# A change to a kernel

A Trainium2 kernel in raw Bass. Each change is traced through the code before it is run; then its result is given, and at the end why.

## The inputs

From the reference program:

~~~python
D_MODEL = 2048
BATCH = 1
SEQ = 512
DEPTH = 1
GRID_W = 64
CTX_LEN = 256
MLA_HEADS = 8
MLA_NOPE = 128
MLA_ROPE = 64
MLA_V = 128
Q_LORA = 512
KV_LORA = 256
ROPE_THETA = 10000.0
Q_BLOCK = 128
ML_HEADS = 4
ML_QK = 128
ML_V = 256
ML_INNER = ML_HEADS * ML_V
ML_CONV = 3
CHUNK = 64
N_GATES = 4 * ML_HEADS
D_FF = 5632
FFN_CONV = 3
MIX_WIDTH = MLA_HEADS * MLA_V + ML_INNER
OFF_CKV = Q_LORA
OFF_KR = Q_LORA + KV_LORA
OFF_U = OFF_KR + MLA_ROPE
OFF_V = OFF_U + ML_INNER
OFF_O = OFF_V + ML_INNER
OFF_G = OFF_O + ML_INNER
IN_COLS = OFF_G + N_GATES
ALPHA = (2.0 * DEPTH) ** 0.25
BETA = (8.0 * DEPTH) ** -0.25
EPS = 1e-6
N_MOD = 6
kernel_name = "hybrid_mla_mlstm_convffn_dit"
~~~

The reference program's inputs, by name, type and shape:

~~~text
x: float32 [1, 512, 2048]
c: float32 [1, 2048]
ctx: float32 [1, 256, 2048]
c_ctx: float32 [2048]
w_ada: float32 [1, 2048, 12288]
b_ada: float32 [1, 12288]
w_in: float32 [1, 2048, 3920]
g_q: float32 [1, 512]
w_uq: float32 [1, 512, 1536]
g_kv: float32 [1, 256]
w_ukv: float32 [1, 256, 2048]
ml_conv_w: float32 [1, 3, 1024]
ml_conv_b: float32 [1, 1024]
w_mq: float32 [1, 4, 256, 128]
w_mk: float32 [1, 4, 256, 128]
b_gate: float32 [1, 16]
g_hn: float32 [1, 4, 256]
w_out: float32 [1, 2048, 2048]
ln1_g: float32 [1, 2048]
ln1_b: float32 [1, 2048]
w_up: float32 [1, 2048, 11264]
ffn_conv_w: float32 [1, 3, 5632]
ffn_conv_b: float32 [1, 5632]
w_down: float32 [1, 5632, 2048]
ln2_g: float32 [1, 2048]
ln2_b: float32 [1, 2048]
~~~

## The kernel

This version passes the check below. Parts that the changes do not touch are left out, as marked.

~~~python
from contextlib import ExitStack
import numpy as np
import concourse.bass as bass
from concourse import mybir
F32 = mybir.dt.float32
F32R = mybir.dt.float32r
ALU = mybir.AluOpType
ACT = mybir.ActivationFunctionType
AX = mybir.AxisListType
P = 128
D = 2048
KT = D // P
LAT = 512
CTX = 256
TOK = CTX + LAT
GRID_W = 64
HEADS = 8
NOPE = 128
ROPE = 64
VD = 128
QD = NOPE + ROPE
Q_LORA = 512
KV_LORA = 256
QK = 4
KVK = 2
ML_HEADS = 4
# ... lines 27 to 39 left out
TB = TOK // P
LB = LAT // P
CB = CTX // P
ALPHA = 2.0 ** 0.25
EPS = 1e-6
ATT_SCALE = float(QD) ** -0.5
# ... lines 46 to 48 left out
V_GQ = 96
V_GKV = 100
# ... lines 51 to 58 left out
C_SWAP = 0
C_KDUP = 128
C_KSWAP = 256
C_COS = 384
C_SIN = C_COS + LAT
# ... lines 64 to 88 left out
    return c, np.eye(P, dtype=np.float32)
# ... lines 90 to 93 left out
        self.eng, self.sem, self.n = eng, sem, 0
    def at(self, value):
        self.n = value
    def after(self, ins):
        ins.then_inc(self.sem, 1)
        self.n = self.n + 1
        self.eng.wait_ge(self.sem, self.n)
# ... lines 101 to 112 left out
def load_and_modulate(nc, io, sb, sem, psum):
    ident, ones, vecs, cT, modT = sb["ident"], sb["ones"], sb["vecs"], sb["cT"], sb["modT"]
    ps = psum["all"]
# ... lines 116 to 125 left out
    w_in = [sem(f"a_w_in{s}") for s in range(4)]
    zeroed = sem("a_zeroed")
    silu_done = sem("a_silu_done")
    turned = sem("a_turned")
    turned_kept = sem("a_turned_kept")
# ... lines 131 to 139 left out
    def rows(ap):
        return ap.rearrange("(r p) -> r p", p=P)
    block = nc.Block()
    with block as block:
        @block.sync
        def _(sp):
# ... lines 146 to 163 left out
            for b in range(TB):
                src = io["ctx"][0, b * P:(b + 1) * P, :] if b < CB else io["x"][0, (b - CB) * P:(b - CB + 1) * P, :]
# ... lines 166 to 186 left out
        def _(dve):
            own = Chain(dve, dve_own)
# ... lines 189 to 196 left out
            for b in range(2):
                last = nc.vector.tensor_tensor(modT[:, :, b], mt[:, :, b], vecs[:, V_ADA:V_ADA + 32], ALU.add)
# ... lines 199 to 248 left out
def project_in(nc, io, sb, sem, psum):
    vecs, cT, ones = sb["vecs"], sb["cT"], sb["ones"]
    ps = psum["all"]
    hT_hi, hT_lo, zq, zkv, krg = sb["hT_hi"], sb["hT_lo"], sb["zq"], sb["zkv"], sb["krg"]
    scratch = io["scratch"]
    def at(name, shape, dtype, kb):
        return nc.alloc_sbuf_tensor_at(name, shape, dtype, offset=SB0 + int(kb * KB))
# ... lines 256 to 285 left out
    v_sent = sb["v_sent"]
# ... lines 287 to 302 left out
    def krg_parts():
        both = [(64, 64 + ROPE, kr_raw[:, :, :])]
        for d in range(2):
            for g in range(2):
                c0 = (2 * d + g) * ML_HEADS
# ... lines 308 to 312 left out
    with block as block:
        @block.sync
        def _(sp):
# ... lines 316 to 318 left out
            def fetch(n, col, half, it=0):
                s = (n - 2) % 4
                sp.dma_start(raw[:, s, :].rearrange("p (k m) -> p k m", m=P),
                             wv[:, 8 * half:8 * half + 8, bass.ds(col, P)]).then_inc(raw_in[s], 16)
# ... lines 323 to 345 left out
        def _(act):
# ... lines 347 to 401 left out
            for c in range(2):
                for s in range(8):
# ... lines 404 to 408 left out
                    elif (c, s) == (0, 3):
                        act.wait_ge(sum_ready, 1)
                        nc.scalar.activation(rms[:, 0:LAT], ps[:, 0, :], ACT.Sqrt, bias=sb["eps"][:],
                                             scale=1.0 / Q_LORA).then_inc(root_ready, 1)
                    elif (c, s) == (0, 4):
                        nc.scalar.activation(sq[:, 0:KVK, :], zkv[:], ACT.Square).then_inc(sq_ready, 1)
                    elif (c, s) == (0, 6):
                        act.wait_ge(sum_ready, 2)
                        nc.scalar.activation(rms[:, LAT:], ps[:, 0:2, :].rearrange("p a b -> p (a b)")[:, 0:TOK],
                                             ACT.Sqrt, bias=sb["eps"][:], scale=1.0 / KV_LORA).then_inc(root_ready, 1)
                act.wait_ge(half_done, V0 + 8 * c + 8)
                for t in range(TB):
                    e = (TB * c + t) % 4
                    if TB * c + t >= 4:
                        act.wait_ge(v_sent[e], 16 * ((TB * c + t) // 4))
                    nc.scalar.activation(v_out[:, e, :], ps[:, 2 + t, :], ACT.Copy).then_inc(v_ready, 1)
                    act.wait_ge(v_ready, 6 * c + t + 1)
                    act.dma_start(scratch["v"][t, :, 512 * c:512 * (c + 1)], v_out[:, e, :]).then_inc(v_sent[e], 16)
        @block.vector
        def _(dve):
            dve.wait_ge(hi_ready, 2)
            for a, b, src in krg_parts():
                last = nc.vector.tensor_tensor(w_lo_full[:, :, a:b], src, w_hi_full[:, :, a:b].bitcast(F32), ALU.subtract)
            last.then_inc(lo_ready, 2)
            lo_part(dve, Q0)
            own = Chain(dve, dve_own)
# ... lines 435 to 441 left out
            def convolve(i, e):
# ... lines 443 to 452 left out
                for src, dst, n in parts:
                    last = nc.vector.scalar_tensor_tensor(dst[:, 1:n], src[:, 0:n - 1], w(0), dst[:, 1:n],
                                                          ALU.mult, ALU.add)
                own.after(last)
                for src, dst, n in parts:
                    last = nc.vector.scalar_tensor_tensor(dst[:, 0:n - 1], src[:, 1:n], w(2), dst[:, 0:n - 1],
# ... lines 459 to 464 left out
            for n in range(V0, N - 1):
                lo_part(dve, n + 1)
                if n in (V0 + 4, V0 + 7):
                    r, z, nk, v, cols = [(0, zq, QK, V_GQ, slice(0, LAT)), (1, zkv, KVK, V_GKV, slice(LAT, LAT + TOK))][n == V0 + 7]
                    dve.wait_ge(root_ready, r + 1)
                    norm.after(nc.vector.reciprocal(rms[:, cols], rms[:, cols]))
                    for k in range(nk):
                        last = nc.vector.scalar_tensor_tensor(z[:, k, :], z[:, k, :], vecs[:, v + k:v + k + 1],
# ... lines 473 to 475 left out
        def _(pe):
            def chunk(n, it, lat, ctx, w_step=None):
                for half in range(2):
                    pe.wait_ge(lo_ready, 4 * it + n + half + 1)
                    for k in range(8):
                        kt = 8 * half + k
                        for p, (w, h) in enumerate([(w_hi, hT_hi), (w_hi, hT_lo), (w_lo, hT_hi)]):
                            first, last = kt == 0 and p == 0, kt == KT - 1 and p == 2
# ... lines 484 to 493 left out
            for e in range(2):
                pe.wait_ge(psum_kept, QK + e)
# ... lines 496 to 533 left out
ADA_COLS = 1024
def sum_ada(nc, io, sb, sem, pool, parts):
    cT = sb["cT"]
    tag = f"ada{parts[0]}"
    def at(name, shape, kb):
        return nc.alloc_sbuf_tensor_at(f"{tag}_{name}", shape, F32, offset=SB0 + int(kb * KB))
# ... lines 540 to 542 left out
    w_in = [sem(f"{tag}_w_in{s}") for s in range(4)]
# ... lines 544 to 546 left out
    own = Chain(pool, own_sem)
    def fetch(part, k):
        c0 = 2 * D + part * ADA_COLS
        pool.dma_start(w[:, k % 4, :], wv[:, k, c0:c0 + ADA_COLS] if isinstance(part, int) else
                       wv[:, k, bass.ds(c0, ADA_COLS)]).then_inc(w_in[k % 4], 16)
    with pool.Fori(0, len(parts)) as i:
        part = i + parts[0]
        own.at((2 * KT - 1) * i)
        for k in range(3):
            fetch(part, k)
        pool.wait_ge(sent, 16 * i)
        for k in range(KT):
            pool.wait_ge(w_in[k % 4], 64 * i + 16 * (k // 4 + 1))
            out = acc[:] if k == 0 else prod[:, k % 2, :]
            own.after(nc.gpsimd.tensor_tensor(out, w[:, k % 4, :], cT[:, k:k + 1].to_broadcast([P, ADA_COLS]), ALU.mult))
            if k + 3 < KT:
                fetch(part, k + 3)
            if k:
                own.after(nc.gpsimd.tensor_tensor(acc[:], acc[:], prod[:, k % 2, :], ALU.add))
        pool.dma_start(io["scratch"]["ada"][bass.ds(part, 1)].rearrange("a p m -> p a m"), acc[:]).then_inc(sent, 16)
    pool.wait_ge(sent, 16 * len(parts))
class GateRows:
    def __init__(self, nc):
        def at(name, shape, kb):
            return nc.alloc_sbuf_tensor_at(name, shape, F32, offset=SB0 + int(kb * KB))
        H = ML_HEADS
        self.arow = at("gr_arow", [H, 2, TOK], 38)
# ... lines 574 to 580 stand in the diff
        self.f = self.gate[:].rearrange("h (d g) t -> h g d t", g=2)[:, 1]
def gate_scans(nc, dve, own, rows, step, arow_ready, erow_ready):
    gate, soft, runs, arow, mrow, erow, init = rows.gate, rows.soft, rows.runs, rows.arow, rows.mrow, rows.erow, rows.init
    ctx, lat = slice(0, CTX), slice(CTX, TOK)
    def back(x):
        return x[:, ::-1]
    order = [(back, lambda x: x), (lambda x: x, back)]
    if step == 0:
        own.after(nc.vector.scalar_tensor_tensor(rows.f, rows.f, 0.0, soft[:], ALU.min, ALU.subtract))
        for d in range(2):
            for part, turn in zip((ctx, lat), order[d]):
                x = turn(gate[:, 2 * d + 1, part])
                last = nc.vector.tensor_tensor_scan(turn(runs[:, d, part]), x, x, 0.0, ALU.add, ALU.bypass)
        own.after(last)
    elif step == 1:
        for d in range(2):
            i_row = gate[:, 2 * d, :]
            nc.vector.tensor_tensor(arow[:, d, lat], i_row[:, lat], runs[:, d, lat], ALU.subtract)
            if d == 0:
                nc.vector.tensor_tensor(arow[:, d, 0:CTX - 1], i_row[:, 0:CTX - 1], runs[:, d, 1:CTX], ALU.add)
                last = nc.vector.tensor_copy(arow[:, d, CTX - 1:CTX], i_row[:, CTX - 1:CTX])
            else:
                nc.vector.tensor_tensor(arow[:, d, 1:CTX], i_row[:, 1:CTX], runs[:, d, 0:CTX - 1], ALU.add)
                last = nc.vector.tensor_copy(arow[:, d, 0:1], i_row[:, 0:1])
        last.then_inc(arow_ready, 1)
        dve.wait_ge(arow_ready, 1)
        own.after(nc.vector.tensor_reduce(init[:, :, 0:1], arow[:, :, ctx], AX.X, ALU.max))
        for d, t in [(0, 0), (1, CTX - 1)]:
            last = nc.vector.tensor_tensor(init[:, d, 1:2], init[:, d, 0:1], runs[:, d, t:t + 1], ALU.max)
        own.after(last)
    else:
        for d in range(2):
            turn = order[d][1]
            x = turn(arow[:, d, lat])
            last = nc.vector.tensor_tensor_scan(turn(mrow[:, d, :]), x, x, init[:, d, 1:2], ALU.max, ALU.max)
        own.after(last)
        own.after(nc.vector.tensor_tensor(erow[:], mrow[:], runs[:, :, lat], ALU.add))
        nc.vector.tensor_scalar(erow[:], erow[:], -1.0, EXP_MAX, ALU.mult, ALU.min)
        nc.vector.tensor_scalar(mrow[:], mrow[:], -1.0, None, ALU.mult).then_inc(erow_ready, 1)
def matrix_memory(nc, io, sb, sem, psum):
    vecs, ident = sb["vecs"], sb["ident"]
    ps = psum["all"]
    yT, rows = sb["yT"], sb["rows"]
    scratch = io["scratch"]
    def at(name, shape, kb):
        return nc.alloc_sbuf_tensor_at(name, shape, F32, offset=SB0 + int(kb * KB))
    H = ML_HEADS
    arow, mrow, erow = rows.arow, rows.mrow, rows.erow
    mask = at("d_mask", [P, 2, P], 21)
    negmb = at("d_negmb", [P, H, 2, LAT], 5)
    cols = at("d_cols", [P, 2, TB + LB, H], 207)
# ... lines 632 to 639 left out
    probT = at("d_probT", [P, 2, TB, LAT], 88)
# ... lines 641 to 662 left out
    prob_ready = sem("d_prob_ready")
# ... lines 664 to 674 left out
    modR, ones = sb["modR"], sb["ones"]
# ... lines 676 to 678 left out
    with block as block:
        @block.sync
        def _(sp):
# ... lines 682 to 696 left out
            for e in range(4):
                sp.wait_ge(sb["v_sent"][e], 16 * 2 * TB // 4)
# ... lines 699 to 711 left out
            sp.wait_ge(prob_ready, 2 * H)
# ... lines 713 to 715 left out
        def _(pool):
            sem.clear_last(pool)
            nc.gpsimd.memset(v1[:, :, :, ML_V:ML_V + 1], 1.0).then_inc(ones_ready, 1)
            sum_ada(nc, io, sb, sem, pool, range(7, 8))
        @block.scalar
        def _(act):
            def keep_spread(n):
                act.wait_ge(spread, n + 1)
                nc.scalar.activation(negmb[:, n // 2, n % 2, :], ps[:, 6 + n % 2, :], ACT.Copy).then_inc(spread_kept, 1)
            def keep_front(h):
# ... lines 726 to 728 left out
                nc.scalar.activation(kT[:, CTX:TOK], ps[:, 1, :], ACT.Copy).then_inc(qk_kept, 1)
                for b in range(TB):
                    act.wait_ge(s_done, TB * h + b + 1)
                    if b == 0 and h >= 2:
                        act.wait_ge(prob_ready, 2 * (h - 1))
                    nc.scalar.activation(sT[:, h % 2, b, :], ps[:, b % 4, :], ACT.Copy).then_inc(s_kept, 1)
# ... lines 735 to 742 left out
            def root(h):
                act.wait_ge(var_ready, h + 1)
                nc.scalar.activation(rstd[:, h % 2, :], mv[:, h % 2, :, 1], ACT.Sqrt, bias=sb["eps"][:]).then_inc(root_ready, 1)
# ... lines 746 to 759 left out
        def _(dve):
            own = Chain(dve, dve_own)
# ... lines 762 to 771 left out
            def weights(h, d):
# ... lines 773 to 777 left out
                for j in range(LB):
                    a, c = span(d, j)
                    last = nc.vector.tensor_tensor(probT[:, d, CB + j, a:c], decay[:, d, CB + j, a:c],
                                                   sT[:, h % 2, CB + j, a:c], ALU.mult)
                own.after(last)
                for j in range(LB):
                    x = probT[:, d, CB + j, j * P:(j + 1) * P]
                    last = nc.vector.tensor_tensor(x, x, mask[:, d, :], ALU.mult)
                last.then_inc(prob_ready, 1)
            def divide(h, d):
                if d == 0 and h >= 2:
                    dve.wait_ge(y_turned, 2 * (h - 1))
                for t in range(LB):
                    src = ps[:, 4 + t % 2, :]
# ... lines 792 to 798 left out
                    if d == 0:
                        nc.vector.tensor_scalar(out, src[:, 0:ML_V], inv, None, ALU.mult).then_inc(num_kept, 1)
                    else:
                        nc.vector.scalar_tensor_tensor(out, src[:, 0:ML_V], inv, out, ALU.mult, ALU.add).then_inc(num_kept, 1)
# ... lines 803 to 825 left out
            nc.vector.tensor_copy(cols[:].rearrange("p a b c -> p (a b c)"), ps[:, 5, 0:2 * (TB + LB) * H]).then_inc(cols_ready, 1)
# ... lines 827 to 848 left out
        def _(pe):
# ... lines 850 to 855 left out
            def front(h):
                pe.wait_ge(qk_in[h % 2], 48 * (h // 2 + 1))
                if h:
                    pe.wait_ge(s_kept, TB * h)
# ... lines 860 to 866 left out
                for b in range(TB):
                    if b >= 4:
                        pe.wait_ge(s_kept, TB * h + b - 3)
                    nc.tensor.matmul(ps[:, b % 4, :], kT[:, b * P:(b + 1) * P], qT[:], start=True,
                                     stop=True).then_inc(s_done, 1)
            def back(h):
                pe.wait_ge(v_in[h % 2], 16 * (h // 2 + 1))
                for d in range(2):
                    pe.wait_ge(prob_ready, 2 * h + d + 1)
# ... lines 876 to 884 left out
            def turn(h):
                pe.wait_ge(normed, h + 1)
                for e in range(2):
                    if h:
                        pe.wait_ge(y_kept, 2 * h + e - 1)
                    for t in range(LB):
                        mm = nc.tensor.transpose(ps[:, 6 + e, t * P:(t + 1) * P], hid[:, h % 2, t, e * P:(e + 1) * P], ident[:])
                    mm.then_inc(y_turned, 1)
            for d in range(2):
                for b in range(TB + LB):
                    src = arow[:, d, b * P:(b + 1) * P] if b < TB else erow[:, d, (b - TB) * P:(b - TB + 1) * P]
                    c0 = (d * (TB + LB) + b) * H
                    mm = nc.tensor.transpose(ps[:, 5, c0:c0 + H], src, ident[0:H, 0:H])
# ... lines 898 to 907 left out
            for h in range(1, H + 2):
# ... lines 909 to 912 left out
                if h >= 2:
                    turn(h - 2)
                if h == H:
                    pe.wait_ge(ada_in, 16)
                    for c in range(2 * KT):
                        mm = nc.tensor.matmul(ps[:, 3, c:c + 1], ada[:, c // 8, c % 8 * P:(c % 8 + 1) * P], ones[:, 0:1],
                                              start=True, stop=True)
                    mm.then_inc(ada_summed, 1)
class FirstLoadsC:
    def __init__(self, nc, stack):
        def at(name, shape, kb):
            return nc.alloc_sbuf_tensor_at(name, shape, F32, offset=SB0 + int(kb * KB))
        self.wq = [at(f"c_wq{s}", [P, QK, 2 * QD], kb) for s, kb in enumerate((150, 54))]
        self.wkv = [at(f"c_wkv{s}", [P, KVK, 4 * P], kb) for s, kb in enumerate((156, 60))]
        self.cst = at("c_cst", [P, C_MASKF], 173)
        self.cst_in = stack.enter_context(nc.semaphore("c_cst_in"))
        self.w_in = [stack.enter_context(nc.semaphore(f"c_w_in{s}")) for s in range(2)]
    def fetch(self, sp, io, pair, s):
        uq = io["w_uq"][0].rearrange("(k p) m -> p k m", p=P)
        ukv = io["w_ukv"][0].rearrange("(k p) m -> p k m", p=P)
        for e in range(2):
            c0 = pair * 2 * QD + e * QD
            sp.dma_start(self.wq[s][:, :, e * NOPE:(e + 1) * NOPE], uq[:, :, bass.ds(c0, NOPE)]).then_inc(self.w_in[s], 16)
            sp.dma_start(self.wq[s][:, :, 2 * NOPE + e * ROPE:2 * NOPE + (e + 1) * ROPE],
                         uq[:, :, bass.ds(c0 + NOPE, ROPE)]).then_inc(self.w_in[s], 16)
        sp.dma_start(self.wkv[s][:], ukv[:, :, bass.ds(pair * 4 * P, 4 * P)]).then_inc(self.w_in[s], 16)
    def fetch_first(self, sp, io):
# ... lines 940 to 968 stand in the diff
    exp_ready = sem("c_exp_ready")
# ... lines 970 to 977 stand in the diff
    soft_own = sem("c_soft_own")
    soft_ready = sem("c_soft_ready")
    arow_ready = sem("c_arow_ready")
    erow_ready = sem("c_erow_ready")
# ... lines 982 to 987 stand in the diff
    block = nc.Block()
    with block as block:
        @block.sync
        def _(sp):
            first_c.fetch(sp, io, 1, 1)
            H = ML_HEADS
            for d in range(2):
                for g in range(2):
                    r = 32 * g + H * d
# ... lines 997 to 1061 stand in the diff
            gates = Chain(dve, gate_own)
            dve.wait_ge(kr_turned, 1)
            dve.wait_ge(cst_in, 16)
            nc.vector.tensor_copy(kr2[:, 0:CTX], ps[:, 4, 0:CTX])
# ... lines 1066 to 1181 stand in the diff
        self.xs = nc.alloc_sbuf_tensor_at("e_xs", [P, 2, LB, P], F32, offset=SB0 + 118 * KB)
        self.raw_in = [stack.enter_context(nc.semaphore(f"f_raw_in{s}")) for s in range(3)]
        self.xs_in = [stack.enter_context(nc.semaphore(f"e_xs_in{s}")) for s in range(2)]
    def fetch_first(self, sp, io):
        out_w = io["w_out"][0].rearrange("(k p) m -> p k m", p=P)
        xv = io["x"][0].rearrange("(t p) m -> p t m", p=P)
        for n in range(2):
            cols = slice(n * P, (n + 1) * P)
            sp.dma_start(self.raw[:, n, :].rearrange("p (k m) -> p k m", m=P), out_w[:, :, cols]).then_inc(self.raw_in[n], 16)
            sp.dma_start(self.xs[:, n], xv[:, :, cols]).then_inc(self.xs_in[n], 16)
def finish(nc, io, sb, sem, psum):
    vecs, modR, ident, ones, eps = sb["vecs"], sb["modR"], sb["ident"], sb["ones"], sb["eps"]
    ps = psum["all"]
    yT, x1T, x1m_hi, x1m_lo = sb["yT"], sb["x1T"], sb["x1m_hi"], sb["x1m_lo"]
    def at(name, shape, dtype, kb):
        return nc.alloc_sbuf_tensor_at(name, shape, dtype, offset=SB0 + int(kb * KB))
    SLOT = KT * P
    first_e = sb["first_e"]
    raw, xs, raw_in, xs_in = first_e.raw, first_e.xs, first_e.raw_in, first_e.xs_in
    w_hi = at("f_w_hi", [P, 2, SLOT], F32R, 158)
    w_lo = at("f_w_lo", [P, 2, SLOT], F32R, 174)
    ada = at("e_ada", [P, 4, ADA_COLS], F32, 190)
    y_hi = at("e_y_hi", [P, KT, LAT], F32R, 54)
    y_lo = at("e_y_lo", [P, KT, LAT], F32R, 86)
    xa = at("e_xa", [P, 2, LAT], F32, 122)
    xp = at("e_xp", [P, 2, LAT], F32, 126)
    total = at("e_total", [P, LAT], F32, 130)
# ... lines 1209 to 1212 left out
    stat = at("e_stat", [P, 8, LB], F32, 207)
# ... lines 1214 to 1264 left out
    turned = sem("g_turned")
    turned_kept = sem("g_turned_kept")
# ... lines 1267 to 1289 left out
    GP, NBP, AG, NAB = range(4)
    block = nc.Block()
    with block as block:
        @block.gpsimd
        def _(pool):
            sem.clear_last(pool)
            def pivoted(m, s, it=0):
# ... lines 1297 to 1302 left out
                nc.gpsimd.tensor_tensor(sqtot[:], sqtot[:], sq[:, s, :], ALU.add).then_inc(sq_added, 1)
# ... lines 1304 to 1324 left out
        def _(sp):
# ... lines 1326 to 1329 left out
            def fetch(n, src, m, it=0, body=1):
                if not isinstance(it, int) or n >= 3:
                    sp.wait_ge(lo_ready, it * body + n - 2)
                sp.dma_start(raw[:, n % 3, :].rearrange("p (k m) -> p k m", m=m), src).then_inc(raw_in[n % 3], 16)
# ... lines 1334 to 1336 left out
            def fetch_xs(n, it=0):
                if not isinstance(it, int) or n >= 2:
                    sp.wait_ge(x_turned, it * 6 + n - 1)
                sp.dma_start(xs[:, n % 2], xv[:, :, bass.ds(it * 6 * P + n * P, P)]).then_inc(xs_in[n % 2], 16)
            def fetch_mlp(n, what, group, it=0):
                kind, j, half = what
# ... lines 1343 to 1364 left out
            for t in range(LB):
                for c, ready in enumerate((out_a_ready, out_b_ready)):
                    sp.wait_ge(ready, t + 1)
                    cols = slice(c * D // 2, (c + 1) * D // 2)
# ... lines 1369 to 1371 left out
        def _(act):
# ... lines 1373 to 1422 left out
            for m in range(KT):
                if m >= 2:
                    act.wait_ge(x1m_ready, m - 1)
                nc.scalar.activation(u[:, m % 2, :], ps[:, 7, :], ACT.Identity, bias=fold[:, NBP, m:m + 1],
                                     scale=fold[:, GP, m:m + 1]).then_inc(u_ready, 1)
# ... lines 1428 to 1430 left out
            def alpha_part(m):
                act.wait_ge(alpha_ready, m - 1) if m >= 2 else act.wait_ge(x1m_ready, KT)
                nc.scalar.activation(u[:, m % 2, :], ps[:, 7, :], ACT.Identity, bias=fold[:, NAB, m:m + 1],
                                     scale=fold[:, AG, m:m + 1]).then_inc(u2_ready, 1)
# ... lines 1435 to 1455 left out
            def keep_turned(q):
                act.wait_ge(turned, q + 1)
                for t in range(LB):
                    last = nc.scalar.activation(xnat[:, t, q * 512:(q + 1) * 512], ps[:, t, :], ACT.Copy)
                last.then_inc(turned_kept, 1)
# ... lines 1461 to 1470 left out
            for t in range(LB):
                nc.scalar.activation(xnat[:, t, :], xnat[:, t, :], ACT.Identity, bias=ginv[:, 1, t:t + 1],
                                     scale=ginv[:, 0, t:t + 1]).then_inc(normed, 1)
        @block.vector
        def _(dve):
            own = Chain(dve, dve_own)
# ... lines 1477 to 1492 left out
            scale = modR[:, 2 * KT:3 * KT]
# ... lines 1494 to 1637 left out
        def _(pe):
# ... lines 1639 to 1713 left out
            def turn(q):
                pe.wait_ge(down_kept, GROUPS * KT - KT + 4 * q + 4)
                if q:
                    pe.wait_ge(turned_kept, q)
                for t in range(LB):
                    for e in range(4):
                        mm = nc.tensor.transpose(ps[:, t, e * P:(e + 1) * P], x1T[:, 4 * q + e, t * P:(t + 1) * P], ident[:])
                mm.then_inc(turned, 1)
# ... lines 1722 to 1729 left out
def trunk_layer(nc, io, last_stage="g"):
    with ExitStack() as stack:
        def at(name, shape, dtype, kb):
            return nc.alloc_sbuf_tensor_at(name, shape, dtype, offset=SB0 + int(kb * KB))
        ps = stack.enter_context(nc.psum_tensor("ps", [P, 8, 512], F32))
        psum = {"all": ps}
        sb = {
# ... lines 1737 to 1756 left out
        sb["v_sent"] = [stack.enter_context(nc.semaphore(f"v_sent{s}")) for s in range(4)]
# ... lines 1758 to 1773 left out
def kernel(**inputs):
# ... lines 1775 to 1777 left out
    consts, ident = host_constants()
    arrays, io = {}, {}
    for name, a in [(n, inputs[n]) for n in IN_NAMES] + [("consts", consts), ("ident", ident)]:
        a = np.ascontiguousarray(a)
        arrays[f"in_{name}"] = a
        io[name] = nc.dram_tensor(f"in_{name}", a.shape, F32, kind="ExternalInput").ap()
    io["out"] = nc.dram_tensor("out", [1, LAT, D], F32, kind="ExternalOutput").ap()
# ... lines 1785 to 1787 left out
~~~

## The check

Each version is built for the chip and then run in the instruction-level simulator with its race detector on. The run must end, and the outputs must be finite and agree with the reference within bounds. A version can fail by a data race, a semaphore race, a deadlock, NaN or inf, wrong values, a read of memory that it has not written, or a refusal by the build. The simulator fills memory that was never written with NaN and refuses most reads of bytes that still belong to an earlier tile.

## Change 1, to the kernel above

~~~diff
--- before.py
+++ after.py
@@ -574,7 +574,7 @@
         self.mrow = at("gr_mrow", [H, 2, LAT], 44)
         self.erow = at("gr_erow", [H, 2, LAT], 48)
         self.gate = at("gr_gate", [H, 4, TOK], 136)
-        self.soft = at("gr_soft", [H, 2, TOK], 64)
+        self.soft = at("gr_soft", [H, 2, TOK], 30)
         self.runs = at("gr_runs", [H, 2, TOK], 73)
         self.init = at("gr_init", [H, 2, 2], 52)
         self.bias = at("gr_bias", [H, 4], 52.25)
@@ -940,29 +940,28 @@
         sp.dma_start(self.cst[:], io["consts"][:, 0:C_MASKF]).then_inc(self.cst_in, 16)
         self.fetch(sp, io, 0, 0)
 def attention(nc, io, sb, sem, psum):
-    vecs, ident, ones = sb["vecs"], sb["ident"], sb["ones"]
+    vecs, ident = sb["vecs"], sb["ident"]
     ps = psum["all"]
     zq, zkv, krg, yT, rows = sb["zq"], sb["zkv"], sb["krg"], sb["yT"], sb["rows"]
+    first_c = sb["first_c"]
+    wq, wkv, cst = first_c.wq, first_c.wkv, first_c.cst
     def at(name, shape, kb):
         return nc.alloc_sbuf_tensor_at(name, shape, F32, offset=SB0 + int(kb * KB))
-    first_c = sb["first_c"]
-    wq, wkv, cst = first_c.wq, first_c.wkv, first_c.cst
     kr2 = at("c_kr2", [P, TOK], 70)
-    qn = at("c_qn", [P, 2, LAT], 83)
-    qr = at("c_qr", [P, LAT], 87)
+    qn = [at(f"c_qn{s}", [P, 2, LAT], kb) for s, kb in enumerate((83, 64))]
+    qr = [at(f"c_qr{s}", [P, LAT], kb) for s, kb in enumerate((87, 68))]
     qr_raw = at("c_qr_raw", [P, LAT], 89)
     rot = at("c_rot", [P, LAT], 91)
-    kn = at("c_kn", [P, 2, TOK], 93)
-    vv = at("c_v", [P, TB, 2 * VD], 99)
+    kn = [at(f"c_kn{s}", [P, 2, TOK], kb) for s, kb in enumerate((93, 160))]
+    vv = [at(f"c_v{s}", [P, TB, 2 * VD], kb) for s, kb in enumerate((99, 166))]
     prob = at("c_prob", [P, 2, TOK], 106)
     probT = at("c_probT", [P, 2, TB, LAT], 112)
     stat = at("c_stat", [P, 4, 2 * LB * 2], 79.5)
     cst_in, w_in = first_c.cst_in, first_c.w_in
     kr_turned = sem("c_kr_turned")
     kr_ready = sem("c_kr_ready")
-    proj_done = sem("c_proj_done")
-    proj_kept = sem("c_proj_kept")
-    swap_done = sem("c_swap_done")
+    piece_done = sem("c_piece_done")
+    piece_kept = sem("c_piece_kept")
     qr_ready = sem("c_qr_ready")
     scores_done = sem("c_scores_done")
     negmax_ready = sem("c_negmax_ready")
@@ -970,8 +969,6 @@
     prob_ready = sem("c_prob_ready")
     turned = sem("c_turned")
     turned_kept = sem("c_turned_kept")
-    out_done = sem("c_out_done")
-    out_kept = sem("c_out_kept")
     dve_own = sem("c_dve_own")
     gate_in = sem("c_gate_in")
     biased = sem("c_biased")
@@ -982,6 +979,20 @@
     gate_own = sem("c_gate_own")
     PAIRS = HEADS // 2
     U = 2 * LB
+    PROJECT = [("q", 0), ("q", 1), ("q", 2), ("swap", 0), ("k", 0), ("k", 1), ("k", 2), ("k", 3), ("v", 0), ("v", 1), ("v", 2)]
+    BEHIND = {0: PROJECT[0:1], 2: PROJECT[1:2], 3: PROJECT[2:4], 4: PROJECT[4:6], 6: PROJECT[6:9], 7: PROJECT[9:11]}
+    def pieces(pair, u):
+        if u == 1:
+            return [("out", 1, pair - 1)] if pair else []
+        if u == 5:
+            return [("out", 0, pair)]
+        return [(kind, n, pair + 1) for kind, n in BEHIND[u]] if pair + 1 < PAIRS else []
+    PIECES = [(kind, n, 0) for kind, n in PROJECT] + [x for pair in range(PAIRS) for u in range(U) for x in pieces(pair, u)]
+    PIECES.append(("out", 1, PAIRS - 1))
+    def count(kind, n, pair):
+        return PIECES.index((kind, n, pair)) + 1
+    def bank(piece):
+        return 6 + PIECES.index(piece) % 2
     def scores(u):
         return ps[:, 2 * (u % 2):2 * (u % 2) + 2, :].rearrange("p a b -> p (a b)")[:, 0:TOK]
     turned_ps = ps[:, 4:6, :].rearrange("p a b -> p (a b)")[:, 0:TOK]
@@ -997,65 +1008,67 @@
                     sp.dma_start(rows.gate[:, 2 * d + g, :], krg[r:r + H, :]).then_inc(gate_in, 16)
             sp.dma_start(rows.bias[:], io["b_gate"][0].rearrange("(g h) -> h g", h=H),
                          allow_slow_non_contiguous=True).then_inc(gate_in, 16)
-            with sp.Fori(1, PAIRS // 2) as i:
-                for s in range(2):
-                    sp.wait_ge(proj_done, 10 * (2 * i + s))
-                    first_c.fetch(sp, io, 2 * i + s, s)
+            for pair in range(2, PAIRS):
+                sp.wait_ge(piece_done, count("v", 2, pair - 2))
+                first_c.fetch(sp, io, pair, pair % 2)
         @block.gpsimd
         def _(pool):
             sem.clear_last(pool)
             sum_ada(nc, io, sb, sem, pool, range(5, 7))
-        first = lambda pair: isinstance(pair, int)
-        def keep_turned(act, pair, u):
-            act.wait_ge(turned, U * pair + u + 1)
-            e, b = divmod(u, LB)
-            nc.scalar.activation(probT[:, e, :, b * P:(b + 1) * P], turned_ps.rearrange("p (a b) -> p a b", b=P),
-                                 ACT.Copy).then_inc(turned_kept, 1)
         @block.scalar
         def _(act):
             soft = Chain(act, soft_own)
-            def attend(pair):
-                for n in range(10):
-                    act.wait_ge(proj_done, 10 * pair + n + 1)
-                    bank = 6 + n % 2
-                    if n == 0:
-                        if not first(pair):
-                            act.wait_ge(qr_ready, 1 * pair)
-                        dst, src = qr_raw[:], ps[:, bank, :]
-                    elif n < 3:
-                        dst, src = qn[:, n - 1, :], ps[:, bank, :]
-                    elif n < 7:
-                        e, half = divmod(n - 3, 2)
-                        cols = slice(0, CTX) if half == 0 else slice(CTX, TOK)
-                        dst, src = kn[:, e, cols], ps[:, bank, 0:cols.stop - cols.start]
-                    else:
-                        t = 2 * (n - 7)
-                        dst, src = vv[:, t:t + 2, :], ps[:, bank, :].rearrange("p (a b) -> p a b", a=2)
-                    nc.scalar.activation(dst, src, ACT.Copy).then_inc(proj_kept, 1)
-                for u in range(U):
-                    act.wait_ge(negmax_ready, U * pair + u + 1)
-                    if u >= 2:
-                        act.wait_ge(turned, U * pair + u - 1)
-                    nc.scalar.activation(prob[:, u % 2, :], scores(u), ACT.Exp, bias=stat[:, 0, u:u + 1],
-                                         scale=ATT_SCALE, accum_out=stat[:, 1, u:u + 1]).then_inc(exp_ready, 1)
-                    if u >= 1:
-                        keep_turned(act, pair, u - 1)
-                    if first(pair) and u == 1:
-                        act.wait_ge(biased, 1)
-                        soft.after(nc.scalar.activation(rows.soft[:], rows.f, ACT.Abs))
-                        soft.after(nc.scalar.activation(rows.soft[:], rows.soft[:], ACT.Exp, scale=-1.0))
-                        nc.scalar.activation(rows.soft[:], rows.soft[:], ACT.Ln, bias=1.0).then_inc(soft_ready, 1)
-                    if first(pair) and u == U - 1:
-                        act.wait_ge(erow_ready, 1)
-                        nc.scalar.activation(rows.erow[:], rows.erow[:], ACT.Exp)
-                keep_turned(act, pair, U - 1)
-                for e in range(2):
-                    act.wait_ge(out_done, 2 * pair + e + 1)
-                    nc.scalar.activation(yT[:, bass.ds(2 * pair + e, 1), :], ps[:, 6 + e:7 + e, :],
-                                         ACT.Copy).then_inc(out_kept, 1)
-            attend(0)
-            with act.Fori(1, PAIRS) as pair:
-                attend(pair)
+            def keep(piece):
+                kind, n, pair = piece
+                act.wait_ge(piece_done, count(*piece))
+                src, s = ps[:, bank(piece), :], pair % 2
+                if kind == "q" and n == 0:
+                    if pair:
+                        act.wait_ge(qr_ready, pair)
+                    dst = qr_raw[:]
+                elif kind == "q":
+                    dst = qn[s][:, n - 1, :]
+                elif kind == "swap":
+                    act.wait_ge(kr_ready, 1)
+                    dst = rot[:]
+                elif kind == "k":
+                    cols = slice(0, CTX) if n % 2 == 0 else slice(CTX, TOK)
+                    dst, src = kn[s][:, n // 2, cols], src[:, 0:cols.stop - cols.start]
+                elif kind == "v":
+                    dst, src = vv[s][:, 2 * n:2 * n + 2, :], src.rearrange("p (a b) -> p a b", a=2)
+                else:
+                    dst = yT[:, 2 * pair + n, :]
+                nc.scalar.activation(dst, src, ACT.Copy).then_inc(piece_kept, 1)
+            def keep_turned(v):
+                act.wait_ge(turned, v + 1)
+                e, b = divmod(v % U, LB)
+                nc.scalar.activation(probT[:, e, :, b * P:(b + 1) * P], turned_ps.rearrange("p (a b) -> p a b", b=P),
+                                     ACT.Copy).then_inc(turned_kept, 1)
+            for kind, n in PROJECT:
+                keep((kind, n, 0))
+            for e in range(4):
+                act.wait_ge(sb["v_sent"][e], 16 * 2 * TB // 4)
+            for v in range(PAIRS * U):
+                pair, u = divmod(v, U)
+                act.wait_ge(negmax_ready, v + 1)
+                if v >= 2:
+                    act.wait_ge(turned, v - 1)
+                nc.scalar.activation(prob[:, u % 2, :], scores(u), ACT.Exp, bias=stat[:, 0, u:u + 1],
+                                     scale=ATT_SCALE, accum_out=stat[:, 1, u:u + 1]).then_inc(exp_ready, 1)
+                for piece in pieces(pair, u):
+                    keep(piece)
+                if v:
+                    keep_turned(v - 1)
+                if v == 1:
+                    act.wait_ge(biased, 1)
+                    soft.after(nc.scalar.activation(rows.soft[:], rows.f, ACT.Abs))
+                    soft.after(nc.scalar.activation(rows.soft[:], rows.soft[:], ACT.Exp, scale=-1.0))
+                    nc.scalar.activation(rows.soft[:], rows.soft[:], ACT.Ln, bias=1.0).then_inc(soft_ready, 1)
+                if v == U - 1:
+                    act.wait_ge(erow_ready, 1)
+                    nc.scalar.activation(rows.erow[:], rows.erow[:], ACT.Exp)
+            keep_turned(PAIRS * U - 1)
+            keep(("out", 1, PAIRS - 1))
         @block.vector
         def _(dve):
             own = Chain(dve, dve_own)
@@ -1066,116 +1079,110 @@
             nc.vector.tensor_tensor(kr2[:, CTX:TOK], ps[:, 5, :], cst[:, C_COS:C_COS + LAT], ALU.mult)
             own.after(nc.vector.tensor_tensor(rot[:], ps[:, 3, :], cst[:, C_SIN:C_SIN + LAT], ALU.mult))
             nc.vector.tensor_tensor(kr2[:, CTX:TOK], kr2[:, CTX:TOK], rot[:], ALU.add).then_inc(kr_ready, 1)
-            base = own.n
+            def rotate(pair):
+                dve.wait_ge(piece_kept, count("swap", 0, pair))
+                if pair >= 2:
+                    dve.wait_ge(scores_done, U * (pair - 1))
+                nc.vector.tensor_tensor(rot[:], rot[:], cst[:, C_SIN:C_SIN + LAT], ALU.mult)
+                own.after(nc.vector.tensor_tensor(qr[pair % 2][:], qr_raw[:], cst[:, C_COS:C_COS + LAT], ALU.mult))
+                nc.vector.tensor_tensor(qr[pair % 2][:], qr[pair % 2][:], rot[:], ALU.add).then_inc(qr_ready, 1)
+            rotate(0)
             dve.wait_ge(gate_in, 80)
             for g in range(4):
                 last = nc.vector.tensor_scalar(rows.gate[:, g, :], rows.gate[:, g, :], rows.bias[:, g:g + 1], None, ALU.add)
             last.then_inc(biased, 1)
-            def attend(pair):
-                own.at(base + (1 + 2 * U) * pair)
-                dve.wait_ge(swap_done, pair + 1)
-                dve.wait_ge(proj_kept, 10 * pair + 10)
-                if not first(pair):
-                    dve.wait_ge(scores_done, U * pair)
-                nc.vector.tensor_tensor(rot[:], ps[:, 5, :], cst[:, C_SIN:C_SIN + LAT], ALU.mult)
-                own.after(nc.vector.tensor_tensor(qr[:], qr_raw[:], cst[:, C_COS:C_COS + LAT], ALU.mult))
-                nc.vector.tensor_tensor(qr[:], qr[:], rot[:], ALU.add).then_inc(qr_ready, 1)
-                for u in range(U):
-                    dve.wait_ge(scores_done, U * pair + u + 1)
-                    own.after(nc.vector.tensor_reduce(stat[:, 2, u:u + 1], scores(u), AX.X, ALU.max))
-                    nc.vector.tensor_scalar(stat[:, 0, u:u + 1], stat[:, 2, u:u + 1], -ATT_SCALE, None, ALU.mult)\
-                      .then_inc(negmax_ready, 1)
-                    dve.wait_ge(exp_ready, U * pair + u + 1)
-                    own.after(nc.vector.reciprocal(stat[:, 2, U + u:U + u + 1], stat[:, 1, u:u + 1]))
-                    nc.vector.tensor_scalar(prob[:, u % 2, :], prob[:, u % 2, :], stat[:, 2, U + u:U + u + 1], None,
-                                            ALU.mult).then_inc(prob_ready, 1)
-                    if first(pair) and 2 <= u < 5:
-                        if u == 2:
-                            dve.wait_ge(soft_ready, 1)
-                        gate_scans(nc, dve, gates, rows, u - 2, arow_ready, erow_ready)
-            attend(0)
-            with dve.Fori(1, PAIRS) as pair:
-                attend(pair)
+            for v in range(PAIRS * U):
+                pair, u = divmod(v, U)
+                dve.wait_ge(scores_done, v + 1)
+                own.after(nc.vector.tensor_reduce(stat[:, 2, u:u + 1], scores(u), AX.X, ALU.max))
+                nc.vector.tensor_scalar(stat[:, 0, u:u + 1], stat[:, 2, u:u + 1], -ATT_SCALE, None, ALU.mult)\
+                  .then_inc(negmax_ready, 1)
+                dve.wait_ge(exp_ready, v + 1)
+                own.after(nc.vector.reciprocal(stat[:, 2, U + u:U + u + 1], stat[:, 1, u:u + 1]))
+                nc.vector.tensor_scalar(prob[:, u % 2, :], prob[:, u % 2, :], stat[:, 2, U + u:U + u + 1], None,
+                                        ALU.mult).then_inc(prob_ready, 1)
+                if 2 <= v < 5:
+                    if v == 2:
+                        dve.wait_ge(soft_ready, 1)
+                    gate_scans(nc, dve, gates, rows, v - 2, arow_ready, erow_ready)
+                if u == 4 and pair + 1 < PAIRS:
+                    rotate(pair + 1)
         @block.tensor
         def _(pe):
+            def do_piece(piece):
+                kind, n, pair = piece
+                number = PIECES.index(piece)
+                if number >= 2:
+                    pe.wait_ge(piece_kept, number - 1)
+                out, s = ps[:, bank(piece), :], pair % 2
+                if kind == "q" and n == 0:
+                    pe.wait_ge(w_in[s], 80 * (pair // 2 + 1))
+                weights = wkv[s][:].rearrange("p k (e m) -> p k e m", m=2 * P)
+                if kind == "q":
+                    c0 = (2 * NOPE, 0, NOPE)[n]
+                    for k in range(QK):
+                        mm = nc.tensor.matmul(out, wq[s][:, k, c0:c0 + P], zq[:, k, :], start=(k == 0), stop=(k == QK - 1))
+                elif kind == "swap":
+                    pe.wait_ge(piece_kept, count("q", 0, pair))
+                    mm = nc.tensor.matmul(out, cst[:, C_SWAP:C_SWAP + P], qr_raw[:], start=True, stop=True)
+                elif kind == "k":
+                    a, b = (0, CTX) if n % 2 == 0 else (CTX, TOK)
+                    for k in range(KVK):
+                        mm = nc.tensor.matmul(out[:, 0:b - a], weights[:, k, n // 2, 0:NOPE], zkv[:, k, a:b],
+                                              start=(k == 0), stop=(k == KVK - 1))
+                elif kind == "v":
+                    for t in range(2):
+                        for k in range(KVK):
+                            mm = nc.tensor.matmul(out[:, t * 256:(t + 1) * 256], zkv[:, k, (2 * n + t) * P:(2 * n + t + 1) * P],
+                                                  weights[:, k, :, NOPE:2 * P], start=(k == 0), stop=(k == KVK - 1))
+                else:
+                    pe.wait_ge(turned_kept, U * pair + LB * (n + 1))
+                    pe.wait_ge(piece_kept, count("v", 2, pair))
+                    for t in range(TB):
+                        mm = nc.tensor.matmul(out, vv[s][:, t, n * VD:(n + 1) * VD], probT[:, n, t, :],
+                                              start=(t == 0), stop=(t == TB - 1))
+                mm.then_inc(piece_done, 1)
+            def score(v):
+                pair, u = divmod(v, U)
+                e, b = divmod(u, LB)
+                s = pair % 2
+                if u == 0:
+                    pe.wait_ge(piece_kept, count("k", 3, pair))
+                    pe.wait_ge(qr_ready, pair + 1)
+                if v >= 2:
+                    pe.wait_ge(exp_ready, v - 1)
+                r = slice(e * ROPE, (e + 1) * ROPE)
+                out = ps[:, 2 * (u % 2):2 * (u % 2) + 2, :]
+                for j, (a, c) in enumerate([(0, 512), (512, TOK)]):
+                    nc.tensor.matmul(out[:, j, 0:c - a], qn[s][:, e, b * P:(b + 1) * P], kn[s][:, e, a:c], start=True, stop=False)
+                    mm = nc.tensor.matmul(out[:, j, 0:c - a], qr[s][r, b * P:(b + 1) * P], kr2[r, a:c], start=False, stop=True)
+                mm.then_inc(scores_done, 1)
+            def turn(v):
+                pe.wait_ge(prob_ready, v + 1)
+                if v:
+                    pe.wait_ge(turned_kept, v)
+                for t in range(TB):
+                    mm = nc.tensor.transpose(ps[:, 4 + t // 4, (t % 4) * P:(t % 4 + 1) * P],
+                                             prob[:, v % 2, t * P:(t + 1) * P], ident[:])
+                mm.then_inc(turned, 1)
             pe.wait_ge(cst_in, 16)
             kr = krg[ROPE:P, :]
             nc.tensor.matmul(ps[:, 4, 0:CTX], cst[ROPE:P, C_KDUP:C_KDUP + P], kr[:, 0:CTX], start=True, stop=True)
             nc.tensor.matmul(ps[:, 5, :], cst[ROPE:P, C_KDUP:C_KDUP + P], kr[:, CTX:TOK], start=True, stop=True)
             nc.tensor.matmul(ps[:, 3, :], cst[ROPE:P, C_KSWAP:C_KSWAP + P], kr[:, CTX:TOK], start=True,
                              stop=True).then_inc(kr_turned, 1)
-            with pe.Fori(0, PAIRS // 2) as i:
-                for s in range(2):
-                    pair = 2 * i + s
-                    pe.wait_ge(w_in[s], 80 * i + 80)
-                    pe.wait_ge(out_kept, 2 * pair)
-                    n = 0
-                    wkvs = wkv[s][:].rearrange("p k (e m) -> p k e m", m=2 * P)
-                    def bank_free(n):
-                        if n >= 2:
-                            pe.wait_ge(proj_kept, 10 * pair + n - 1)
-                    for c0 in (2 * NOPE, 0, NOPE):
-                        bank_free(n)
-                        for k in range(QK):
-                            mm = nc.tensor.matmul(ps[:, 6 + n % 2, :], wq[s][:, k, c0:c0 + P], zq[:, k, :], start=(k == 0), stop=(k == QK - 1))
-                        mm.then_inc(proj_done, 1)
-                        n += 1
-                    pe.wait_ge(proj_kept, 10 * pair + 1)
-                    pe.wait_ge(kr_ready, 1)
-                    nc.tensor.matmul(ps[:, 5, :], cst[:, C_SWAP:C_SWAP + P], qr_raw[:], start=True, stop=True)\
-                      .then_inc(swap_done, 1)
-                    for e in range(2):
-                        for a, b in [(0, CTX), (CTX, TOK)]:
-                            bank_free(n)
-                            for k in range(KVK):
-                                mm = nc.tensor.matmul(ps[:, 6 + n % 2, 0:b - a], wkvs[:, k, e, 0:NOPE], zkv[:, k, a:b],
-                                                      start=(k == 0), stop=(k == KVK - 1))
-                            mm.then_inc(proj_done, 1)
-                            n += 1
-                    for t in range(0, TB, 2):
-                        bank_free(n)
-                        for tt in range(2):
-                            for k in range(KVK):
-                                mm = nc.tensor.matmul(ps[:, 6 + n % 2, tt * 256:(tt + 1) * 256],
-                                                      zkv[:, k, (t + tt) * P:(t + tt + 1) * P], wkvs[:, k, :, NOPE:2 * P],
-                                                      start=(k == 0), stop=(k == KVK - 1))
-                        mm.then_inc(proj_done, 1)
-                        n += 1
-                    def score(u):
-                        e, b = divmod(u, LB)
-                        if u < 2:
-                            pe.wait_ge(prob_ready, U * pair)
-                        else:
-                            pe.wait_ge(exp_ready, U * pair + u - 1)
-                        r = slice(e * ROPE, (e + 1) * ROPE)
-                        out = ps[:, 2 * (u % 2):2 * (u % 2) + 2, :]
-                        for j, (a, c) in enumerate([(0, 512), (512, TOK)]):
-                            nc.tensor.matmul(out[:, j, 0:c - a], qn[:, e, b * P:(b + 1) * P], kn[:, e, a:c], start=True, stop=False)
-                            mm = nc.tensor.matmul(out[:, j, 0:c - a], qr[r, b * P:(b + 1) * P], kr2[r, a:c], start=False, stop=True)
-                        mm.then_inc(scores_done, 1)
-                    def turn(u):
-                        pe.wait_ge(prob_ready, U * pair + u + 1)
-                        pe.wait_ge(turned_kept, U * pair + u)
-                        for t in range(TB):
-                            mm = nc.tensor.transpose(ps[:, 4 + t // 4, (t % 4) * P:(t % 4 + 1) * P],
-                                                     prob[:, u % 2, t * P:(t + 1) * P], ident[:])
-                        mm.then_inc(turned, 1)
-                    def weigh(e):
-                        pe.wait_ge(turned_kept, U * pair + LB * (e + 1))
-                        for t in range(TB):
-                            mm = nc.tensor.matmul(ps[:, 6 + e, :], vv[:, t, e * VD:(e + 1) * VD], probT[:, e, t, :],
-                                                  start=(t == 0), stop=(t == TB - 1))
-                        mm.then_inc(out_done, 1)
-                    pe.wait_ge(proj_kept, 10 * pair + 10)
-                    pe.wait_ge(qr_ready, pair + 1)
-                    for u in range(U + 1):
-                        if u < U:
-                            score(u)
-                        if u >= 1:
-                            turn(u - 1)
-                        if u == LB + 2:
-                            weigh(0)
-                    weigh(1)
+            for kind, n in PROJECT:
+                do_piece((kind, n, 0))
+            pe.wait_ge(kr_ready, 1)
+            for v in range(PAIRS * U):
+                pair, u = divmod(v, U)
+                score(v)
+                for piece in pieces(pair, u):
+                    do_piece(piece)
+                if v:
+                    turn(v - 1)
+            turn(PAIRS * U - 1)
+            do_piece(("out", 1, PAIRS - 1))
 class FirstLoadsE:
     def __init__(self, nc, stack):
         self.raw = nc.alloc_sbuf_tensor_at("f_raw", [P, 3, KT * P], F32, offset=SB0 + 134 * KB)
~~~

### Trace

1. Hunks in order.
- `gr_soft` moves from 64 to 30.
- The `ones` local goes. `qn`, `qr`, `kn` and `vv` become two slots each, with second slots at 64, 68, 160 and 166.
- `proj_*`, `swap_done` and `out_*` semaphores become `piece_done` and `piece_kept`.
- `PROJECT`, `BEHIND`, `PIECES`, `count` and `bank` are new. Pieces use banks 6 and 7 alternately.
- SP: weight fetches for pairs 2 and 3 wait on `piece_done`.
- ACT: unrolled over 32 steps, with `keep` pieces and a `v_sent` wait.
- DVE: `rotate(pair)` is split off, and the swap result now reaches `rot` through ACT.
- PE: projection of pair+1 is interleaved with the scores of pair.

2. Space, in KiB. `wq[1]` is 4*384*4 = 6: 54-60. `wkv[1]` is 4: 60-64. `qn[1]` is 4: 64-68. `qr[1]` is 2: 68-70. `kr2` is 3: 70-73, then `runs` 73-79. `wq[0]` 150-156, `wkv[0]` 156-160, `kn[1]` 160-166, `vv[1]` 166-172, `cst` from 173. The printed buffers touch but do not overlap. `probT` is 112-136 and `gate` 136-148.

3. Does `soft` at 30-36 hit a live buffer? The placements of `yT`, `zq`, `zkv` and `krg` are left out. The printed neighbours (`negmb` 5-21, `mask` 21-22, `rows` 38-53) leave 22-54 as the likely home of the 32 KiB `yT`. `soft` would then lie over heads 4 to 6. Head 4 is kept at pair 2, u 5, v = 21. `soft` is last read by `gate_scans` step 0 at v = 2 on DVE, closed by `own.after`. ACT's `act.wait_ge(negmax_ready, v + 1)` from v = 3 on follows that read, so even this overlap is ordered.

4. Old tenants of 160-172 and 64-70: can a `v_out` DMA from `project_in` still be reading there? It has 12 transfers over 4 slots, 3 each, total 48. ACT waits `16 * 2 * TB // 4` = 48 per slot before the main loop, and it writes `kn[1]`, `vv[1]`, `qn[1]` and `soft` only inside it. DVE's first write of `qr[1]` waits for the pair 1 swap kept by ACT, so it is covered too. DMA completion is the full count, as the Trainium skill's DMA page requires.

5. Piece list. Indices 0-10 are pair 0. Then come q0 (11), q1 (12), q2 (13), swap (14), k0 (15), k1 (16), out0 of pair 0 (17), k2 (18), k3 (19), v0 (20), v1 (21), v2 (22). Pair 1's loop adds q0 of pair 2 (23) and out1 of pair 0 (24). All are unique, so `index` is sound. ACT and PE both iterate `pieces(pair, u)` in that order. At pair 3 only out1 of pair 2 and out0 of pair 3 remain, then the appended out1 of pair 3. Both engines end with it.

6. Banks 6 and 7: piece number m waits `piece_kept >= m - 1`, which means piece m-2, the last user of its bank, has been kept. ACT reads after `piece_done`, attached to the last matmul; matmuls complete in order. No conflict.

7. Deadlock, first trips. PE does pieces 0-10. ACT's swap keep needs `kr_ready`, which DVE gives after `kr_turned`, issued by PE first. Step v = 0: PE issues score(0) and q0. ACT does exp(0), which needs only negmax, and keeps q0. v = 3: piece 14 waits for 13 kept, that is q1, kept at ACT v = 2. v = 6: v0 (20) waits for 19 kept, that is k2. ACT keeps k2 after exp(6), needing score(6), already issued, and `turned >= 5`, from turn(4) at PE v = 5. ACT's earlier `keep_turned(4)` is also satisfied. v = 5: out0 waits `turned_kept >= 4`; `keep_turned(3)` runs at ACT v = 4 and turn(3) at PE v = 4. No cycle.

8. Middle and last trips. v = 8: score waits for k3 of pair 1 and `qr_ready >= 2`. DVE's `rotate(1)` sits after v = 4 and needs the swap kept at v = 3. v = 9: out1 waits `turned_kept >= 8`; both turn(7) and its keep happen at v = 8. Final: turn(31) and its keep, then out1 of pair 3 waits 32. All are met.

9. Rewrites of slots. `qr_raw`: ACT waits `qr_ready >= pair`. `rot`: the first ACT write waits `kr_ready`; later ones follow q0 of the same pair, which waited `qr_ready`. `qr[0]` for pair 2: DVE waits `scores_done >= 8`. `kn[0]` and `qn[0]` for pair 2 are kept from v = 10, past a `piece_done` that PE signals after score(7). `vv[0]` is rewritten at v = 14, and its last read, out1 of pair 0, was at v = 9. `probT` half 0 is rewritten at v = 9 after out0 at v = 5; half 1 at v = 13 after out1 at v = 9.

10. Could `rotate` read `rot` too early on DVE? The in-place multiply has no wait of its own. The second multiply's `own.after` waits for the later instruction, and VectorE is strict FIFO per the Trainium skill's PSUM page, with a full instruction between. The final add also has its wait for `qr`.

11. PSUM 0-5. The key read uses banks 3, 4 and 5. Score(1) writes bank 3 and turn(0) bank 4, both behind `pe.wait_ge(kr_ready, 1)`. Score(0) uses banks 0 and 1. Score(v) waits `exp_ready >= v - 1`, and exp(v-2) itself followed the reduce through `negmax_ready`. The dropped `prob_ready` wait guarded nothing else here. `prob` rewrite waits `turned >= v - 1`, that is turn(v-2). Turn(v) waits `turned_kept >= v`.

12. Weights. Pair 2's fetch waits for v2 of pair 0 (count 11), and PE waits `w_in[0] >= 160`, five DMAs of 16 twice. Pair 3 waits for v2 of pair 1 and uses 160 on slot 1. Pair 1 was fetched at the start, 80.

13. Operands. V pieces write 256-column halves of one bank, one closed group after the other. ACT copies [P,2,256] into `vv`, [P,512] into `yT` and `rot`. Score accumulation is adjacent. `own` has no loop register left, so its counts rise plainly. The shapes and engines are legal.

14. Forecast: nothing fails on the printed lines. The riskiest new access is ACT writing `kn[1]` and `vv[1]` over older `project_in` space, closed by the four `v_sent` waits at 48. The residual doubt is the unseen placement of tenants near 30 and 160-172. The version is expected to pass.

Verdict before the run: it passes the check (chance of passing: 87 in 100).

### Result

The version passed the check.

## Why change 1 passed

A near version failed with a data race:

~~~text
RaceCondition: Single-core race (core 0)
WRITE(c_rot_3384) without proper synchronization with prior op READ(c_rot_3384) which is DVE instruction #180, but this WRITE is only synchronized with DVE instructions through #176.
Prior Instruction I-3987 : DVE TensorTensor wait:S[c_dve_own]>=1 out=[dt.float32@c_kr2_3378_set+256:[[768, 128], [1, 512]]] in=[dt.float32@c_kr2_3378_set+256:[[768, 128], [1, 512]], dt.float32@c_rot_3384_set:[[512, 128], [1, 512]]] op=AluOpType.add  update:S[c_kr_ready]++1
[cut]
~~~

From that version to this one:

~~~diff
--- before.py
+++ after.py
@@ -1030,4 +1030,5 @@
                     dst = qn[s][:, n - 1, :]
                 elif kind == "swap":
+                    act.wait_ge(kr_ready, 1)
                     dst = rot[:]
                 elif kind == "k":
@@ -1046,4 +1047,6 @@
             for kind, n in PROJECT:
                 keep((kind, n, 0))
+            for e in range(4):
+                act.wait_ge(sb["v_sent"][e], 16 * 2 * TB // 4)
             for v in range(PAIRS * U):
                 pair, u = divmod(v, U)
~~~

The easiest place to break is `rot`. The old kernel left the swap result in PSUM bank 5. PE waited on `kr_ready` before that matmul, and DVE alone wrote `rot`. Now ACT copies the swap result into `rot`, while PE's `pe.wait_ge(kr_ready, 1)` has moved behind the whole pair 0 projection. PE's swap piece waits only for earlier pieces to be kept, so `piece_done` says nothing about DVE's final key add.

The near version shows the gap. The message names a WRITE of `c_rot_3384` against the READ by I-3987, the add that reads `rot`, writes `kr2` and ends in `S[c_kr_ready]++1`. The read is DVE #180, but the write is ordered only through #176. In this version `act.wait_ge(kr_ready, 1)` stands directly before `dst = rot[:]`, so the copy follows that add's completion. For later pairs, the q0 copy on ACT waits `qr_ready >= pair` before the swap copy, which covers the previous `rotate`.

The rule comes from the message and the code: a write from another engine needs a wait that covers the last reader's completion. The Trainium skill's architecture overview likewise says that engines synchronize only through semaphores.

On a chip. No chip run of this version is shown, and a pass in the simulator leaves that open.

The trace in hindsight. The forecast was right. Step 9 decided it: "the first ACT write waits `kr_ready`", with later writes behind q0's `qr_ready` wait. Step 7 had already shown that this wait closes no cycle. The recount agrees: swap of pair 1 is index 14, out0 of pair 0 is 17, v2 of pair 1 is 22, and the weight waits are 80 and 160.

Step 3 guessed where `yT` lies, and step 4 rested on partly left-out `project_in` placements. The pass settles both doubts, near 30 and at 160-172, for the simulator only.

To carry over. When a PSUM result that was read in place is instead copied by another engine into an existing scratch buffer, find that buffer's last reader and check that the copying engine waits for it, especially if a producer-side wait moved later in the same change.
